# Transformer block: adaptive norms, Fourier/attention/convolution mixing, 32 routed experts, final norm

A Trainium2 kernel in Tile, and a series of changes to it. Each change is traced through the code, then its result is given.

The kernel runs 256 tokens of width 1024, held in `xs`, through modulated normalisation, a mixing stage driven by the named steps in `STEPS`, and 32 routed experts in groups of four. Weights stream through `slab` slots that `take` and `drop` account for, and small expert tiles live in pool `mo`, mostly with one slot per tag. For each expert the tensor engine gathers up to 32 tokens with the one-hot tile `fsr`, `hidden` and `project_down` (for the last expert, `hidden` and `quarters`) apply the expert, and a finished group, the last one apart, is added by `scatter` into the PSUM tiles `py`, which start out holding `xs`. `py` keeps four of the seven tag `b` banks throughout, and tokens beyond the capacity are handled by `overflow` under `tc.If`. Semaphores derived from tile accesses and waits for tile slots order the engines.

## The inputs

The reference program's inputs, by name, type and shape:

~~~text
x: float32 [1, 256, 1024]
c: float32 [1, 1024]
ctx: float32 [1, 256, 1024]
c_ctx: float32 [1024]
w_ada: float32 [1, 1024, 6144]
b_ada: float32 [1, 6144]
norm1: float32 [1, 1024]
norm2: float32 [1, 1024]
w_in: float32 [1, 1024, 2560]
w_fourier: float32 [1, 256, 256]
w_conv: float32 [1, 3, 256]
rpb: float32 [1, 8, 15, 31]
w_out: float32 [1, 1024, 1024]
w_rg: float32 [1, 1024, 4]
b_rg: float32 [1, 4]
w_re: float32 [1, 1024, 32]
b_re: float32 [1, 32]
w_gate: float32 [1, 32, 1024, 512]
w_up: float32 [1, 32, 1024, 512]
w_down: float32 [1, 32, 512, 1024]
norm_final: float32 [1024]
~~~

## The kernel

This version passes the check below. Parts that the changes do not touch are left out, as marked.

~~~python
import math
from contextlib import ExitStack
from functools import partial
from itertools import product
import numpy as np
import concourse.bass as bass
import concourse.tile as tile
from concourse import mybir
from concourse.masks import make_identity
from concourse._compat import with_exitstack
F32 = mybir.dt.float32
F32R = mybir.dt.float32r
BF16 = mybir.dt.bfloat16
I32 = mybir.dt.int32
U32 = mybir.dt.uint32
AF = mybir.ActivationFunctionType
OP = mybir.AluOpType
AX = mybir.AxisListType
PSUM = bass.MemoryType.PSUM
P = 128
D = 1024
SEQ = 256
NJ = D // P
HEADS = 8
DH = 64
GW = 64
ROWS = SEQ // GW
KW = 16
NG, EPG = 4, 8
NE = NG * EPG
DE = 512
CAP = 32
EPS = 1e-6
NEG = -1e30
OFF = 1000.0
PIECES = ((0, 0, 256), (1, 0, 256), (2, 0, 256), (3, 0, 128), (3, 128, 256))
NSLAB = 10
MIX = (0, 1, 6, 7, 2, 3, 4, 5)
ORDER = (0, 1, 4, 2, 3, 5, 6, 7)
CA = {}
# ... lines 41 to 45 left out
CA_W = _n
CB = {}
# ... lines 48 to 51 left out
CB_W = _n
STEPS = """
# ... lines 54 to 67 left out
def tile_kernel(ctx: ExitStack, tc: tile.TileContext, x, cx, small_a, small_b, b_g1, b_g2, w_ada, w_in, w_out, w_gu, w_dn, out):
    nc = tc.nc
    PE, DVE, ACT, POOL, SP = nc.tensor, nc.vector, nc.scalar, nc.gpsimd, nc.sync
    ctx.enter_context(tc.manual_schedule())
    keep = ctx.enter_context(tc.tile_pool(name="keep", bufs=1, side="left"))
    slabs = ctx.enter_context(tc.tile_pool(name="slabs", bufs=1, side="left"))
    pro = ctx.enter_context(ExitStack())
    pp = pro.enter_context(tc.tile_pool(name="pre", bufs=1, side="right"))
    ps = pro.enter_context(tc.tile_pool(name="ps", bufs=1, space=PSUM))
    def blk(i, n=P):
        return slice(i * n, (i + 1) * n)
    live = set()
    more = []
    def take(name, dt=F32):
        if more and more[-1] is None:
            more[-1] = name
            return more[0].tile([P, 4096], dt, name=name, tag="slab", bufs=1)
        assert len(live) < NSLAB, sorted(live)
        live.add(name)
        return slabs.tile([P, 4096], dt, name=name, tag="slab", bufs=NSLAB)
    def hold(name, dt=F32):
        t = take(name, dt)
        POOL.tensor_copy(t[:, 0:1], zero)
        return t
# ... lines 92 to 131 left out
    def drop(*names):
        for n in names:
            if more and more[-1] == n:
                more[-1] = None
            else:
                live.remove(n)
    xs = keep.tile([P, 2, D], F32, name="xs")
    sa = keep.tile([P, CA_W], F32, name="sa")
# ... lines 140 to 162 left out
    acc = pp.tile([P, 2048], F32, name="acc")
    pump()
    ident = keep.tile([P, P], F32, name="ident")
    make_identity(nc, ident)
    ones = keep.tile([P, P], F32, name="ones")
    DVE.memset(ones, 1.0)
    onesb = keep.tile([P, P], BF16, name="onesb")
    DVE.memset(onesb, 1.0)
    cst = keep.tile([P, 8], F32, name="cst")
# ... lines 172 to 177 left out
    iota_e = keep.tile([P, NE], F32, name="iota_e")
    POOL.iota(iota_e, pattern=[[1, NE]], base=0, channel_multiplier=0, allow_small_or_imprecise_dtypes=True)
    iota_r = keep.tile([P, CAP], F32, name="iota_r")
    POOL.tensor_scalar(iota_r, iota_e[:, 0:CAP], -OFF, None, op0=OP.add)
    trib = keep.tile([P, P], BF16, name="trib")
    POOL.tensor_scalar(trib, io_i, 0.0, None, op0=OP.is_gt)
    def inv_rms(dst, ss):
        ACT.activation(dst, ss, AF.Sqrt, bias=eps, scale=1.0 / D)
        DVE.reciprocal(dst, dst)
    def normalise(src):
        for s in range(2):
            st = pp.tile([P, 2], F32, name="st", bufs=2)
            ACT.activation(xnb[s], src[:, s, :], AF.Square, accum_out=st[:, 0:1])
            inv_rms(st[:, 1:2], st[:, 0:1])
            DVE.tensor_scalar(xnb[s], src[:, s, :], st[:, 1:2], None, op0=OP.mult)
    def transposed():
        for s in range(2):
            for h in range(2):
                pt = ps.tile([P, 4, P], F32, name="b", tag="b", bufs=8)
                for j in range(4):
                    PE.transpose(pt[:, j, :], xnb[s][:, blk(4 * h + j)], ident)
                (ACT.copy if h else DVE.tensor_copy)(ut[:, 4 * h:4 * h + 4, s * P:(s + 1) * P], pt)
    ACT.activation(sct[:, :, 0], sa[:, CA["c"]], AF.Silu)
    ACT.activation(sct[:, :, 1], sa[:, CA["cc"]], AF.Silu)
    scx = keep.tile([P, NJ], F32, name="scx")
    DVE.tensor_copy(scx, sct[:, :, 0])
    step = {}
    def at(name):
        def put(f):
            step[name] = f
            return f
        return put
    def each(form, *ranges):
        def put(f):
            for k in product(*ranges):
                step[form.format(*k)] = partial(f, *k)
            return f
        return put
    held = {}
    def bank(shape=(P, 512), key=None):
        b = ps.tile(list(shape), F32, name="b", tag="b", bufs=8)
        if key is not None:
            held[key] = b
        return b
# ... lines 222 to 240 left out
    def _(g):
        pb = bank((64, 8, 64), ("band", g))
        for i in range(8):
            ck = 8 * g + i
            PE.matmul(pb[:, i, 0:56], g8[:, 63 - ck:127 - ck], rpb3, start=True, stop=True)
    def banded(rl, g):
        src = held["band", g][:, :, 0:56].rearrange("p c (h r) -> p h r c", r=7)
        mk = sa[64 * rl:64 * rl + 64, CA["mask"]][:, 8 * g:8 * g + 8]
        DVE.tensor_tensor(bt[64 * rl:64 * rl + 64, :, :, 8 * g:8 * g + 8], src[:, :, 1 - rl:7 - rl, :],
                          mk[:, None, None, :].to_broadcast([64, HEADS, 6, 8]), OP.add)
# ... lines 251 to 256 left out
    def _(c):
        pa = bank(key=("ar", c))
        w = loaded["ada0", c].rearrange("p (j f) -> p j f", j=NJ)
        for j in range(NJ):
            for q in range(4):
                PE.matmul(pa[blk(q, 32), 0:128], sct[:, j, :], w[:, j, blk(q)], start=(j == 0), stop=(j == NJ - 1))
        drop(f"ada0_{c}")
        pump()
    @each("rq{}", range(4))
    def _(c):
        ACT.copy(rq[c % 2], held["ar", c][:, 0:128])
    def columns(key, r, n):
        pt = bank((P, n // P, P), key)
        for cb in range(n // P):
            PE.transpose(pt[:, cb, :], r[:, cb * P:(cb + 1) * P], ident)
    def column(key):
        return held[key].rearrange("p c (q r) -> p r q c", q=4)
    @each("fc{}", range(4))
    def _(c):
        columns(("fc", c), rq[c % 2], 128)
    @each("fa{}", range(4))
    def _(c):
        js = blk(c, 2)
        DVE.tensor_tensor(m1[:, :, :, js], column(("fc", c))[:, 0:2, :, 0].rearrange("p s (k c) -> p s k c", k=2),
                          b1[:, None, :, js].to_broadcast([P, 2, 2, 2]), OP.add)
        DVE.scalar_tensor_tensor(a1[:, :, js], a1[:, :, js], 1.0, sa[:, CA["n1"]][:, js][:, None, :].to_broadcast([P, 2, 2]), op0=OP.add, op1=OP.mult)
    def tokens(s):
        return slice(s * SEQ, (s + 1) * SEQ)
    @each("U{}{}", range(2), range(4))
    def _(s, c):
        for j in (2 * c, 2 * c + 1):
            u = ut[:, j, tokens(s)]
            if c == 0:
                DVE.tensor_scalar(u, u, a1[:, s, j:j + 1], sh1[:, s, j:j + 1], op0=OP.mult, op1=OP.add)
            else:
                ACT.activation(u, u, AF.Identity, bias=sh1[:, s, j:j + 1], scale=a1[:, s, j:j + 1])
    @each("H{}{}", range(2), range(4))
    def _(s, c):
        for j in (2 * c, 2 * c + 1):
            ACT.copy(uhl[0][:, j, tokens(s)], ut[:, j, tokens(s)])
    @each("L{}{}", range(2), range(4))
    def _(s, c):
        for j in (2 * c, 2 * c + 1):
            DVE.tensor_tensor(uhl[1][:, j, tokens(s)], ut[:, j, tokens(s)], uhl[0][:, j, tokens(s)].bitcast(F32), OP.subtract)
    st = slab_g[:, 1280:1284].rearrange("p (k n) -> p k n", k=2)
    @each("sq{}", range(2))
    def _(k):
        ACT.activation(xnb[k], cs[:, k, :], AF.Square, accum_out=st[:, k, 0:1])
        ACT.activation(st[:, k, 1:2], st[:, k, 0:1], AF.Sqrt, bias=eps, scale=1.0 / D)
    @each("rc{}", range(2))
    def _(k):
        DVE.reciprocal(st[:, k, 1:2], st[:, k, 1:2])
        DVE.tensor_scalar(xnb[k], cs[:, k, :], st[:, k, 1:2], None, op0=OP.mult)
    @each("y{}", range(2))
    def _(k):
        for h in range(2):
            pt = bank((P, 4, P), ("ctx", k, h))
            for j in range(4):
                PE.transpose(pt[:, j, :], xnb[k][:, blk(4 * h + j)], ident)
        if k:
            drop("c")
            pump()
    @each("z{}", range(2))
    def _(k):
        DVE.tensor_copy(ut[:, 0:4, SEQ + k * P:SEQ + (k + 1) * P], held["ctx", k, 0])
    @each("w{}", range(2))
    def _(k):
        ACT.copy(ut[:, 4:8, SEQ + k * P:SEQ + (k + 1) * P], held["ctx", k, 1])
# ... lines 325 to 335 left out
    def _(n):
        piece("ada1", n // 4, n // 2, n % 2, acc[:, blk(n % 2, D)])
    @each("e{}", range(12))
    def _(n):
        piece("ada2", n // 4, n % 8, 0, area()["acc2"])
    def sum_rows(key, a, bias=False):
        pa = bank((P, 256), key)
        for q in range(4):
            if bias:
                r = slice(32 * (q // 2), 32 * (q // 2) + 1)
                PE.matmul(pa[blk(q, 32), :], ones[r, 0:32], bq[r, blk(q % 2, 256)], start=True, stop=False)
            PE.matmul(pa[blk(q, 32), :], ones[:, 0:32], a[:, blk(q, 256)], start=not bias, stop=True)
    def area():
        f = loaded["small", 0]
        return {"dft": f[:, CB["dft"]].rearrange("p (t f) -> p t f", t=2), "bd": f[:, CB["bd"]].rearrange("p (s f) -> p s f", s=2),
                "wf": f[:, CB["wf"]].rearrange("p (m f) -> p m f", m=2), "w12": f[:, 1280:2304].rearrange("p (s m f) -> p s m f", s=2, m=2),
                "at": f[:, 512:1024].rearrange("p (m f) -> p m f", m=2), "vo": f[:, 1024:1280].rearrange("p (m f) -> p m f", m=2),
                "rg1": f[:, 2048:2304], "acc2": f[:, 2304:3328], "r2": f[:, 3328:3584], "yf": f[:, 3584:4096].rearrange("p (m f) -> p m f", m=2),
                "pt2": [f[:, blk(i, 1024)].rearrange("p (k n) -> p k n", k=4) for i in range(2)]}
    sh2 = keep.tile([P, 1, NJ], F32, name="sh2")
    a2 = keep.tile([P, 1, NJ], F32, name="a2")
    g1b, junk = acc[:, 0:D], acc[:, D:2 * D]
    wr = sa[:, CA["wr"]].rearrange("p (j f) -> p j f", j=NJ)
    lb = keep.tile([P, 40], F32, name="lb")
# ... lines 360 to 370 left out
    def _():
        DVE.tensor_tensor(a2.rearrange("p o (q c) -> p (o q) c", q=4), column("co2")[:, 0, :, :],
                          sa[:, CA["b2"]][:, 8:16].rearrange("p (q c) -> p q c", q=4), OP.add)
        DVE.scalar_tensor_tensor(a2[:, 0, :], a2[:, 0, :], 1.0, sa[:, CA["n2"]], op0=OP.add, op1=OP.mult)
        DVE.tensor_tensor(wr, wr, a2[:, 0, :, None].to_broadcast([P, NJ, 40]), OP.mult)
    @at("lb")
    def _():
        pl = bank((P, 40), "lb")
        for j in range(NJ):
            PE.matmul(pl[0:1, :], sh2[:, 0, j:j + 1], wr[:, j, :], start=(j == 0), stop=(j == NJ - 1))
# ... lines 381 to 396 left out
    def _(q):
        PE.matmul(bank((P, 256), ("sp", q)), ones[32 * q:32 * q + 1, :], area()["rg1"][32 * q:32 * q + 1, :], start=True, stop=True)
    @each("sq1{}", range(4))
    def _(q):
        ACT.copy(g1b[:, blk(q, 256)], held["sp", q])
    TERMS = ((0, 0), (0, 1), (1, 0))
# ... lines 403 to 405 left out
    def _(n):
        kind, i, c = chunks[n]
        ws = split[n] = pp.tile([P, 2, 1024], F32R, name="ws", tag="ws", bufs=3)
        ACT.copy(ws[:, 0], loaded[kind, i][:, blk(c, 1024)])
# ... lines 410 to 419 left out
    def project(i, c, outs, which=None):
# ... lines 421 to 431 left out
        for n, (_, po, (st, mv), head, tail) in enumerate(todo):
            begins = c == 0 and head and not any(po is s for s in seen)
            seen.append(po)
            PE.matmul(po, st, mv, start=begins, stop=(c == 3 and tail and not any(po is v[1] for v in todo[n + 1:])))
    XT, CT, ALL = slice(0, SEQ), slice(SEQ, 2 * SEQ), slice(0, 512)
    @each("fg{}", range(4))
    def _(c):
        if c == 0:
            bank((P, 2, SEQ), "pf"), bank((P, 2, SEQ), "pg")
        project(0, c, [[(held["pf"][:, t, :], XT, blk(t), False) for t in range(2)], [(held["pg"][:, m, :], blk(2 + m), XT, True) for m in range(2)]])
    def keys(c):
        project(1, c, [[(held["pk", m], blk(m), ALL, True)] for m in range(4)])
    def keys0(which):
        if which == 0:
            for m in range(4):
                bank((P, 512), ("pk", m))
        project(1, 0, [[(held["pk", m][:, s], blk(m), s, True) for s in (XT, CT)] for m in range(4)], which)
    each("k{}", range(1, 4))(keys)
    step["kx0"], step["k0"] = partial(keys0, 0), partial(keys0, 1)
    step["ft"] = lambda: DVE.tensor_copy(ft, held["pf"])
    step["gb"] = lambda: ACT.copy(gbt, held["pg"])
    @at("kv")
    def _():
        drop("u")
        kv = hold("kv")
        held["kt"], held["vt"] = [kv[:, blk(i, 2048)].rearrange("p (m n) -> p m n", m=4) for i in range(2)]
        pump()
    @each("kt{}", range(4))
    def _(m):
        ACT.copy(held["kt"][:, m, :], held["pk", m])
    @each("v{}", range(4))
    def _(c):
        if c == 0:
            for t in range(4):
                bank((P, 512), ("pv", t))
        project(3, c, [[(held["pv", t], ALL, blk(t), False)] for t in range(4)])
    @each("vt{}", range(4))
    def _(t):
        ACT.copy(held["vt"][:, t, :], held["pv", t])
    def pairs(i, key, c):
        if c == 0:
            for k in range(2):
                bank((P, 2, SEQ), (key, k))
        project(i, c, [[(held[key, k][:, m, :], blk(2 * k + m), XT, True) for m in range(2)] for k in range(2)])
    each("q{}", range(4))(partial(pairs, 2, "pq"))
    each("c{}", range(4))(partial(pairs, 4, "pc"))
    step["qt0"] = lambda: ACT.copy(qt[:, 0:2, :], held["pq", 0])
    step["qt1"] = lambda: DVE.tensor_copy(qt[:, 2:4, :], held["pq", 1])
    def mixed(high, j, src):
        cat = held["cat"]
        if high:
            ACT.copy(cat[:, 0, j, :], src)
        else:
            DVE.tensor_tensor(cat[:, 1, j, :], src, cat[:, 0, j, :].bitcast(F32), OP.subtract)
    @each("ch{}", range(2))
    def _(s):
        pj = bank((P, 2, 256), ("ch", s))
        for m in range(2):
            PE.matmul(pj[:, m, :], area()["bd"][:, s, :], area()["wf"][:, m, :], start=True, stop=True)
    @each("w1{}", range(2))
    def _(s):
        ACT.copy(area()["w12"][:, s], held["ch", s])
    @each("po{}", range(2))
    def _(m):
        pj = bank((P, SEQ), ("po", m))
        for t in range(2):
            PE.matmul(pj, ft[:, t, blk(m)], area()["dft"][:, t, :], start=(t == 0), stop=(t == 1))
    @each("at{}", range(2))
    def _(m):
        ACT.copy(area()["at"][:, m, :], held["po", m])
    ev, od = slice(0, 129), slice(129, 256)
    @each("fo{}", range(2))
    def _(o):
        pj = bank((P, SEQ), ("fo", o))
        for n, (m, s, c) in enumerate(((0, 0, ev), (1, 0, ev), (0, 1, od), (1, 1, od))):
            PE.matmul(pj[:, c], area()["w12"][:, s, m, blk(o)], area()["at"][:, m, c], start=(n == 0), stop=(n == 3))
    @each("fy{}", range(2))
    def _(o):
        ACT.copy(area()["vo"][:, o, 0:127], held["fo", o][:, od])
        ACT.copy(area()["yf"][:, o, ev], held["fo", o][:, ev])
    @each("fz{}", range(2))
    def _(o):
        y, v, pj = area()["yf"][:, o, :], area()["vo"][:, o, 0:127], held["fo", o]
        DVE.tensor_tensor(y[:, od], pj[:, 127:0:-1], v[:, ::-1], OP.subtract)
        DVE.tensor_tensor(y[:, 1:128], pj[:, 1:128], v, OP.add)
    each("mf{}", range(2))(lambda o: mixed(True, o, area()["yf"][:, o, :]))
    each("ml{}", range(2))(lambda o: mixed(False, o, area()["yf"][:, o, :]))
    wc = sa[:, CA["conv"]]
    step["cv0"] = lambda: ACT.copy(ct, held["pc", 0])
    @at("cv1")
    def _():
        DVE.memset(cp[:, :, 0:SEQ + 2:SEQ + 1], 0.0)
        DVE.tensor_tensor(cp[:, :, 1:SEQ + 1], held["pc", 1], ct, OP.mult)
    @each("cw{}", range(2))
    def _(m):
        z = ct[:, m, :]
        DVE.tensor_scalar(z, cp[:, m, 0:SEQ], wc[:, m:m + 1], None, op0=OP.mult)
        for i in (1, 2):
            DVE.scalar_tensor_tensor(z, cp[:, m, i:SEQ + i], wc[:, 2 * i + m:2 * i + m + 1], z, op0=OP.mult, op1=OP.add)
        DVE.tensor_tensor(z, z, gbt[:, m, :], OP.mult)
    each("cm{}", range(2))(lambda m: mixed(True, 6 + m, ct[:, m, :]))
    each("cl{}", range(2))(lambda m: mixed(False, 6 + m, ct[:, m, :]))
    pb = [[acc[:, blk(2 * i + hh, 512)] for hh in range(2)] for i in range(2)]
    mxs = pp.tile([P, 8, 4], F32, name="mx")
    @each("s{}", range(8))
    def _(u):
        m, t = divmod(u, 2)
        for hh in range(2):
            o = DH * hh
            PE.matmul(bank(key=("s", u, hh)), qt[o:o + DH, m, blk(t)], held["kt"][o:o + DH, m, :], start=True, stop=True)
    @each("X{}", range(8))
    def _(u):
        m, t = divmod(u, 2)
        for hh in range(2):
            p, s, mx = pb[t][hh], held["s", u, hh], mxs[:, 2 * (u % 4) + hh, :]
            j0 = 2 - 2 * t
            DVE.tensor_tensor_reduce(p[:, 0:256].rearrange("p (r c) -> p r c", r=4), s[:, 0:256].rearrange("p (r c) -> p r c", r=4),
                                     bt[:, 2 * m + hh, j0:j0 + 4, :], -0.125, 3.0e38, OP.add, OP.min, mx[:, 0:1])
            DVE.tensor_tensor_reduce(p[:, 256:512], s[:, 256:512], zero.to_broadcast([P, 256]), -0.125, mx[:, 0:1], OP.add, OP.min, mx[:, 1:2])
    @each("E{}", range(8))
    def _(u):
        for hh in range(2):
            p, mx = pb[u % 2][hh], mxs[:, 2 * (u % 4) + hh, :]
            ACT.activation(p, p, AF.Exp, bias=mx[:, 1:2], scale=-1.0, accum_out=mx[:, 2:3])
    @each("R{}", range(8))
    def _(u):
        mx, p = mxs[:, 2 * (u % 4):2 * (u % 4) + 2, :], pb[u % 2][0]
        DVE.reciprocal(mx[:, :, 3:4], mx[:, :, 2:3])
        DVE.tensor_scalar(p, p, mx[:, 0, 3:4], None, op0=OP.mult)
    @each("S{}", range(8))
    def _(u):
        p = pb[u % 2][1]
        ACT.activation(p, p, AF.Copy, scale=mxs[:, 2 * (u % 4) + 1, 3:4])
    @each("t{}", range(8))
    def _(u):
        for hh in range(2):
            pt = bank((P, 4, P), ("t", u, hh))
            for k in range(4):
                PE.transpose(pt[:, k, :], pb[u % 2][hh][:, blk(k)], ident)
    each("y{}_", range(8))(lambda u: DVE.tensor_copy(area()["pt2"][0][:, :, blk(u % 2)], held["t", u, 0]))
    each("z{}_", range(8))(lambda u: ACT.copy(area()["pt2"][1][:, :, blk(u % 2)], held["t", u, 1]))
    @each("p{}", range(4))
    def _(m):
        po = bank((P, SEQ), ("p", m))
        for k in range(4):
            for hh in range(2):
                PE.matmul(po[blk(hh, DH), :], held["vt"][:, k, blk(2 * m + hh, DH)], area()["pt2"][hh][:, k, :], start=(k == 0), stop=(k == 3))
    each("ph{}", range(4))(lambda m: mixed(True, 2 + m, held["p", m]))
    each("pl{}", range(4))(lambda m: mixed(False, 2 + m, held["p", m]))
    @each("m{}t{}{}", range(NJ), range(2), range(2))
# ... lines 582 to 589 left out
    def freed(*names):
        drop(*names)
        pump()
    step["dg"], step["da"] = partial(freed, "g"), partial(freed, "a")
    step["duh"], step["dkv"] = partial(freed, "uh", "ul"), partial(freed, "kv")
    step["df"], step["dcat"] = partial(freed, "f"), partial(freed, "cat")
    lg = keep.tile([P, 2, 8 + NE], F32, name="lg")
    gl, le = lg[:, :, 0:8], lg[:, :, 8:]
    ss = keep.tile([P, 4], F32, name="ss")
    mg = keep.tile([P, 2, 8], F32, name="mg")
    ig = keep.tile([P, 2, 8], U32, name="ig")
    sm = keep.tile([P, 2, 16], F32, name="sm")
    ng = keep.tile([P, 2, NG], F32, name="ng")
    me = keep.tile([P, 2, 8], F32, name="me")
    ie = keep.tile([P, 2, 8], U32, name="ie")
    oh = keep.tile([P, 2, 2, NE], F32, name="oh")
    msk = keep.tile([P, 2, NE], BF16, name="msk")
    cmb = keep.tile([P, 2, NE], F32, name="cmb")
    rk = keep.tile([P, 2, NE], F32, name="rk")
    step["tb"] = lambda: ACT.activation(rr, zero.to_broadcast([P, 2]), AF.Sqrt)
    @each("x{}{}", range(2), range(2))
    def _(t, h):
        hs = blk(h, 512)
        DVE.tensor_tensor(junk[:, hs], held["yo", t, h], g1b[:, hs], OP.mult)
        DVE.tensor_tensor(xs[:, t, hs], junk[:, hs], xs[:, t, hs], OP.add)
    @each("tx{}{}", range(2), range(2))
    def _(t, h):
        pt = bank((P, 4, P), ("tx", t, h))
        for j in range(4):
            PE.transpose(pt[:, j, :], xs[:, t, blk(4 * h + j)], ident)
    @each("sx{}{}", range(2), range(2))
    def _(t, h):
        ACT.activation(junk[:, blk(h, 512)], xs[:, t, blk(h, 512)], AF.Square, accum_out=ss[:, 2 * t + h:2 * t + h + 1])
    @each("cx{}{}", range(2), range(2))
    def _(t, h):
        if "x1t" not in held:
            held["x1t"] = pp.tile([P, NJ, SEQ], F32, name="x1t", tag="ws", bufs=3)
        DVE.tensor_copy(held["x1t"][:, 4 * h:4 * h + 4, blk(t)], held["tx", t, h])
    @each("lg{}{}", range(2), range(2))
    def _(t, h):
        if ("pl", t) not in held:
            bank((P, 40), ("pl", t))
            held["n", t] = 0
        for j in range(4 * h, 4 * h + 4):
            PE.matmul(held["pl", t], held["x1t"][:, j, blk(t)], wr[:, j, :], start=held["n", t] == 0, stop=held["n", t] == NJ - 1)
            held["n", t] += 1
    @each("rr{}", range(2))
    def _(t):
        DVE.tensor_tensor(rr[:, t:t + 1], ss[:, 2 * t:2 * t + 1], ss[:, 2 * t + 1:2 * t + 2], OP.add)
        inv_rms(rr[:, t:t + 1], rr[:, t:t + 1])
    def route(t):
        lv = le[:, t, :].rearrange("p (g e) -> p g e", g=NG)
        return [lambda: DVE.scalar_tensor_tensor(lg[:, t, :], held["pl", t], rr[:, t:t + 1], lb, op0=OP.mult, op1=OP.add),
                lambda: DVE.max(mg[:, t, :], gl[:, t, :]),
                lambda: DVE.max_index(ig[:, t, :], mg[:, t, :], gl[:, t, :]),
                lambda: DVE.tensor_tensor(ng[:, t, :], iota_e[:, 0:NG], ig[:, t, 0:1].to_broadcast([P, NG]), OP.not_equal),
                lambda: DVE.scalar_tensor_tensor(lv, ng[:, t, :, None].to_broadcast([P, NG, EPG]), NEG, lv, op0=OP.mult, op1=OP.add),
                lambda: DVE.max(me[:, t, :], le[:, t, :]),
                lambda: DVE.max_index(ie[:, t, :], me[:, t, :], le[:, t, :]),
                lambda: DVE.tensor_tensor(oh[:, t], iota_e[:, None, :].to_broadcast([P, 2, NE]), ie[:, t, 0:2, None].to_broadcast([P, 2, NE]), OP.is_equal),
                lambda: DVE.tensor_tensor(msk[:, t, :], oh[:, t, 0, :], oh[:, t, 1, :], OP.add)]
    def run(names):
        for name in names.split():
            step[name]()
    run("g8 b0 b1 Ba0 B0 Ba1")
    normalise(xs)
    run("B1")
    transposed()
    run(STEPS)
    def onehot(g, st, *ts):
        for t in ts or (slice(0, 2),):
            r = rk[:, t, 4 * g:4 * g + 4]
            n = list(st[:, t].shape)
            DVE.tensor_tensor(st[:, t], r[..., None].to_broadcast(n), iota_r[:, None, :].to_broadcast(n) if len(n) == 3 else
                              iota_r[:, None, None, :].to_broadcast(n), OP.is_equal)
        return st
    fsr = keep.tile([P, 2, 4, CAP], F32, name="fsr")
    def place(t, p):
        return [lambda: DVE.scalar_tensor_tensor(rk[:, t, :], msk[:, t, :], -OFF, p, op0=OP.mult, op1=OP.add),
                lambda: onehot(0, fsr, t),
                lambda: DVE.tensor_scalar(fsr[:, t], fsr[:, t], rr[:, t:t + 1], None, op0=OP.mult)]
    routes = route(0), route(1)
    for fs in routes:
        fs.pop(0)()
    pro.close()
    ACT.activation(sm[:, :, 3], zero.to_broadcast([P, 2]), AF.Exp)
    over = keep.tile([P, 1], I32, name="over")
    ge = keep.tile([P, 2, NG], F32, name="ge")
    more += [ctx.enter_context(tc.tile_pool(name="more", bufs=1, side="right")), None]
    pump()
    mo = ctx.enter_context(tc.tile_pool(name="mo", bufs=1, side="right", reuse_waits="tile"))
    pm = ctx.enter_context(tc.tile_pool(name="pm", bufs=1, space=PSUM))
    def mbank(shape=(P, 512), tag="b"):
        return pm.tile(list(shape), F32, name="m", tag=tag, bufs={"b": 7, "f": 1}[tag])
    py = {}
    for a, b in ((0, 512), (512, 768), (768, 1024)):
        whole = mbank((P, 2, 256)) if a else None
        for t in range(2):
            py[t, a, b] = whole[:, t, :] if a else mbank()
            PE.matmul(py[t, a, b], ident, xs[:, t, a:b], start=(t == 0 or not a), stop=False)
    pr = mbank((P, 3, NE))
    for fs in zip(*routes):
        for f in fs:
            f()
    PE.matmul(pr[:, 0, :], trib, msk[:, 0, :], start=True, stop=True)
    for i, first_ in ((1, trib), (2, onesb)):
        PE.matmul(pr[:, i, :], onesb, msk[:, 0, :], start=True, stop=False)
        PE.matmul(pr[:, i, :], first_, msk[:, 1, :], start=False, stop=True)
    for fs in zip(place(0, pr[:, 0, :]), place(1, pr[:, 1, :])):
        for f in fs:
            f()
    DVE.tensor_reduce(most, pr[:, 2, :], axis=AX.X, op=OP.max)
    for t in range(2):
        DVE.tensor_scalar(sm[:, t, 1:2], mg[:, t, 0:1], -1.0, None, op0=OP.mult)
        ACT.activation(ge[:, t, :], gl[:, t, 0:4], AF.Exp, bias=sm[:, t, 1:2], scale=1.0, accum_out=sm[:, t, 2:3])
    DVE.tensor_tensor(sm[:, :, 6:7], me[:, :, 1:2], me[:, :, 0:1], OP.subtract)
    ACT.activation(sm[:, :, 7:8], sm[:, :, 6:7], AF.Exp)
    ACT.activation(sm[:, :, 3:4], sm[:, :, 6:7], AF.Silu)
    def weights():
        DVE.tensor_scalar(over, most, float(CAP), None, op0=OP.is_gt)
        DVE.tensor_scalar(sm[:, :, 8:9], sm[:, :, 7:8], 1.0, None, op0=OP.add)
        DVE.tensor_tensor(sm[:, :, 8:9], sm[:, :, 8:9], sm[:, :, 2:3], OP.mult)
        DVE.reciprocal(sm[:, :, 10:11], sm[:, :, 8:9])
        DVE.tensor_tensor(sm[:, :, 11:12], sm[:, :, 10:11], sm[:, :, 7:8], OP.mult)
        DVE.tensor_tensor(oh, oh, sm[:, :, 10:12, None].to_broadcast([P, 2, 2, NE]), OP.mult)
        DVE.tensor_tensor(cmb, oh[:, :, 0, :], oh[:, :, 1, :], OP.add)
    state = {}
    def group(g):
        st = fst if g == 0 else onehot(g, mo.tile([P, 2, 4, CAP], F32, name="st"))
        if g:
            DVE.tensor_tensor(fsr, st, rr[:, :, None, None].to_broadcast([P, 2, 4, CAP]), OP.mult)
        state[g] = [st, None, None]
    def weighted(g):
        sw = mo.tile([P, 2, 4, CAP], F32, name="sw", tag="sw")
        POOL.tensor_tensor(sw, state[g][0], cmb[:, :, 4 * g:4 * g + 4, None].to_broadcast([P, 2, 4, CAP]), OP.mult)
        return sw
    def turned(g, sw):
        pg = mbank((P, 2, P))
        for t in range(2):
            PE.transpose(pg[:, t, :], sw[:, t], ident)
        state[g][1] = mo.tile([P, 2, P], F32, name="sl", tag="sl")
        ACT.copy(state[g][1], pg)
        return pg
    def gathered(e):
        pg = mbank((P, 256))
        for t in range(2):
            for q in range(4):
                PE.matmul(pg[32 * q:32 * q + 32, :], fsr[:, t, e % 4, :], xs[:, t, blk(q, 256)], start=(t == 0), stop=(t == 1))
        gt = mo.tile([P, 256], F32, name="gt", tag="gt")
        (DVE.tensor_copy if e == 0 else ACT.copy)(gt, pg)
        return gt
    def placed(e, gt):
        pt = mbank((P, 2, 4, CAP))
        for c in range(2):
            PE.transpose(pt[:, c], gt[:, blk(c)], ident)
        dst = xg[:, e % 4].rearrange("p (q c) n -> p c q n", c=2)
        for v, op, src in ((a2, OP.mult, pt), (sh2, OP.add, dst)):
            w = v.rearrange("p o (q c) -> p (o c) q", c=2)[..., None].to_broadcast([P, 2, 4, CAP])
            DVE.tensor_tensor(dst, src, w, op)
    def scatter(g):
        _, sl, yg = state[g]
        for (t, a, b), p in py.items():
            PE.matmul(p, sl[:, t, :], yg[:, a:b], start=False, stop=False)
    def hidden(e, between={}):
        wgu = [loaded[f"gu{h}", e].rearrange("p (s j f) -> p s j f", s=2, j=4) for h in range(2)]
        pg = mbank((P, 2, P))
        for j in range(NJ):
            for q in range(4):
                PE.matmul(pg[32 * q:32 * q + 32], xg[:, e % 4, j, :], wgu[j // 4][:, :, j % 4, q * P:(q + 1) * P],
                          start=(j == 0), stop=(j == NJ - 1))
            if j % 4 == 3:
                drop(f"gu{j // 4}_{e}")
                pump()
            for f in between.get(j, ()):
                f()
        sg = mo.tile([P, P], F32, name="sg", tag="sg", bufs=2)
        ACT.activation(sg, pg[:, 0, :], AF.Silu)
        hh = mo.tile([P, P], F32, name="hh", bufs=2)
        DVE.tensor_tensor(hh, pg[:, 1, :], sg, OP.mult)
        for f in between.get(NJ, ()):
            f()
        pt = mbank((P, P))
        PE.transpose(pt, hh, ident)
        ht = mo.tile([P, P], F32, name="ht")
        DVE.tensor_copy(ht, pt)
        for f in between.get(NJ + 1, ()):
            f()
        return ht
    def project_down(e, ht, yg, i):
        wdn = loaded["dn", e].rearrange("p (q k f) -> p q k f", q=4, k=4)
        pd = mbank((P, 256))
        for k in range(4):
            for q in range(4):
                PE.matmul(pd[32 * q:32 * q + 32, :], ht[:, 32 * k:32 * k + 32], wdn[:, q, k, :], start=(k == 0), stop=(k == 3))
        drop(f"dn_{e}")
        pump()
        for q in range(4):
            rows = blk(q, 32)
            DVE.tensor_tensor(yg[blk(i, 32), blk(q, 256)], pd[rows, :], g2q[rows, :], OP.mult)
    def upto(e):
        got = {}
        def fetch():
            got["gt"] = gathered(e + 1)
        def put():
            placed(e + 1, got["gt"])
        if e in (15, NE - 1):
            return hidden(e)
        return hidden(e, {NJ: [fetch], NJ + 1: [put]})
    def expert(e):
        g, i = divmod(e, 4)
        ht = upto(e)
        if i == 2 and g < NE // 4 - 1:
            group(g + 1)
        if i == 0:
            if g not in (0, 4):
                scatter(g - 1)
            state[g][2] = mo.tile([P, D], F32, name="yg", tag="yg")
        project_down(e, ht, state[g][2], i)
        if i == 1:
            state[g][1] = weighted(g)
        if i == 2:
            pg = turned(g, state[g][1])
            if e > NE - 4:
                for q in range(4):
                    (ACT.copy if q % 2 else DVE.tensor_copy)(sl1[blk(q, 32)], pg[blk(3, 32)])
    def gain_rows():
        for h in range(2):
            pb = mbank((P, 4, P))
            for j in range(4):
                PE.matmul(pb[:, j, :], sa[:, CA["nf"]][:, 4 * h + j:4 * h + j + 1].to_broadcast([P, P]), ident, start=True, stop=True)
            ACT.copy(nfb[:, blk(h, 512)], pb)
    def gate_rows():
        for q in range(4):
            pb = mbank((P, 256))
            PE.matmul(pb, ones[32 * q:32 * q + 1, :], rg[32 * q:32 * q + 1, :], start=True, stop=True)
            ACT.copy(g2b[:, blk(q, 256)], pb)
    def overflow():
        late = mo.tile([P, 2, NE], F32, name="late")
        DVE.scalar_tensor_tensor(late, rk, CAP - OFF - 0.5, cmb, op0=OP.is_gt, op1=OP.mult)
        for t in range(2):
            xt = mo.tile([P, D], F32, name="xt", tag="yg")
            DVE.tensor_scalar(xt, xs[:, t, :], rr[:, t:t + 1], None, op0=OP.mult)
            xf = mo.tile([P, NJ, P], F32, name="xf", tag="xg")
            for j in range(NJ):
                pt = mbank((P, P), "f")
                PE.transpose(pt, xt[:, blk(j)], ident)
                DVE.tensor_scalar(xf[:, j, :], pt, a2[:, 0, j:j + 1], sh2[:, 0, j:j + 1], op0=OP.mult, op1=OP.add)
            for e in range(NE):
                gu = w_gu[e].rearrange("h p (s j f) -> p h s j f", s=2, j=4)
                dn = w_dn[e].rearrange("p (q k f) -> p q k f", q=4, k=4)
                for k in range(4):
                    pg = mbank((P, 2, P), "f")
                    for s in range(2):
                        w = mo.tile([P, NJ, P], F32, name="fw", tag="yg")
                        for h in range(2):
                            POOL.dma_start(w[:, 4 * h:4 * h + 4, :], gu[:, h, s, :, blk(k)])
                        for j in range(NJ):
                            PE.matmul(pg[:, s, :], w[:, j, :], xf[:, j, :], start=(j == 0), stop=(j == NJ - 1))
                    sg = mo.tile([P, P], F32, name="fs", tag="sg", bufs=2)
                    ACT.activation(sg, pg[:, 0, :], AF.Silu)
                    DVE.tensor_tensor(sg, pg[:, 1, :], sg, OP.mult)
                    for q in range(4):
                        wd = mo.tile([P, 256], F32, name="fd", tag="sw")
                        POOL.dma_start(wd, dn[:, q, k, :])
                        pd = mbank((P, 256), "f")
                        PE.matmul(pd, sg, wd, start=True, stop=True)
                        y = mo.tile([P, 256], F32, name="fy", tag="sl")
                        DVE.tensor_scalar(y, pd, late[:, t, e:e + 1], None, op0=OP.mult)
                        pd = mbank((P, 256), "f")
                        PE.matmul(pd, ones[32 * q:32 * q + 1, :], rg[32 * q:32 * q + 1, :], start=True, stop=True)
                        DVE.tensor_tensor(y, y, pd, OP.mult)
                        p = py[(t, 0, 512) if q < 2 else (t, 256 * q, 256 * q + 256)]
                        PE.matmul(p[:, blk(q, 256)] if q < 2 else p, ident, y, start=False, stop=False)
    def tokens():
        return mo.tile([P, 4, NJ, CAP], F32, name="xg", tag="xg")
    fst = mo.tile([P, 2, 4, CAP], F32, name="st")
    xg = tokens()
    group(0)
    placed(0, gathered(0))
    g2q = mo.tile([P, 256], F32, name="g2q")
    pq = mbank((P, 256))
    for q in range(4):
        PE.matmul(pq[blk(q, 32), :], ones[32 * q:32 * q + 1, 0:32], rg[32 * q:32 * q + 1, :], start=True, stop=True)
    ACT.copy(g2q, pq)
    onehot(0, fst)
    weights()
    for e in range(NE - 4):
        expert(e)
        if e == 15:
            scatter(3)
            n_over = nc.values_load(over[0:1, 0:1], min_val=0, max_val=1)
            with tc.If(n_over > 0):
                overflow()
            xg = tokens()
            placed(e + 1, gathered(e + 1))
    g = NE // 4 - 1
    expert(NE - 4)
    fin = take("fin")
    g2b, nfb = fin[:, 0:D], fin[:, D:2 * D]
    junk, sl1 = fin[:, 2 * D:2 * D + 512], fin[:, 2 * D + 512:2 * D + 768].rearrange("p (t n) -> p t n", t=2)
    gate_rows()
    expert(NE - 3)
    gain_rows()
    expert(NE - 2)
    _, sl, yg = state[g]
    e = NE - 1
    fs = mo.tile([P, 8, 2], F32, name="fst")
    n = 3 * CAP
    def group_add(k):
        (t, a, b), p = list(py.items())[k]
        PE.matmul(p, sl[0:n, t, :], yg[0:n, a:b], start=False, stop=False)
    ht = hidden(e, {3: [partial(group_add, k) for k in (0, 1, 2)], 6: [partial(group_add, 3)], 7: [partial(group_add, k) for k in (4, 5)]})
    py = {(t, a): p for (t, a, b), p in py.items()}
    yg1 = mo.tile([P, D], F32, name="yg1", tag="yg")
    ACT.activation(fs[:, 7, :], zero.to_broadcast([P, 2]), AF.Sqrt)
    wdn = loaded["dn", e].rearrange("p (q k f) -> p q k f", q=4, k=4)
    def quarters(q, a, b):
        cs = slice(256 * q + a, 256 * q + b)
        pd = mbank((P, b - a))
        for k in range(4):
            PE.matmul(pd[blk(k, 32), :], ht[:, blk(k, 32)], wdn[:, q, k, a:b], start=True, stop=True)
        DVE.tensor_tensor(yg1[:, cs], pd, g2b[:, cs], OP.mult)
    def add(q, a, b):
        p0 = (0, 0, 512, 768)[q]
        cs = slice(256 * q + a, 256 * q + b)
        full = q > 0 and b == 256
        for t in range(2):
            PE.matmul(py[t, p0][:, cs.start - p0:cs.stop - p0], sl1[:, t, :], yg1[:, cs], start=False, stop=(full and (t == 1 or q < 2)))
    def squares(q):
        p0 = (0, 0, 512, 768)[q]
        cs = slice(p0, 256 * q + 256)
        for t in range(2):
            ACT.activation(junk[:, 0:cs.stop - p0], py[t, p0], AF.Square, accum_out=fs[:, q, t:t + 1])
    quarters(*PIECES[0])
    quarters(*PIECES[1])
# ... lines 925 to 928 left out
    squares(1)
    add(*PIECES[2])
    quarters(*PIECES[4])
    squares(2)
    add(*PIECES[3])
    add(*PIECES[4])
    for t in range(2):
        DVE.tensor_tensor(xs[:, t, 0:512], py[t, 0], nfb[:, 0:512], OP.mult)
    DVE.tensor_tensor(fs[:, 4, :], fs[:, 1, :], fs[:, 2, :], OP.add)
    DVE.tensor_scalar(fs[:, 4, :], fs[:, 4, :], 1.0 / D, EPS, op0=OP.mult, op1=OP.add)
    squares(3)
    for t in range(2):
        ACT.activation(fs[:, 5, t:t + 1], fs[:, 3, t:t + 1], AF.Sqrt, bias=fs[:, 4, t:t + 1], scale=1.0 / D)
    DVE.reciprocal(fs[:, 6, :], fs[:, 5, :])
    drop(f"dn_{e}")
    a, b = 512, 768
    r = [fs[:, 6, t:t + 1] for t in range(2)]
    DVE.tensor_scalar(xs[:, 0, 0:a], xs[:, 0, 0:a], r[0], None, op0=OP.mult)
    SP.dma_start(out[blk(0), 0:a], xs[:, 0, 0:a])
    ACT.activation(xs[:, 1, 0:a], xs[:, 1, 0:a], AF.Copy, scale=r[1])
    ACT.dma_start(out[blk(1), 0:a], xs[:, 1, 0:a])
    for t in range(2):
        for c in (a, b):
            DVE.scalar_tensor_tensor(xs[:, t, c:c + 256], py[t, c], r[t], nfb[:, c:c + 256], op0=OP.mult, op1=OP.mult)
        SP.dma_start(out[blk(t), a:], xs[:, t, a:])
def _constants():
    n = np.arange(SEQ)
    th = 2.0 * np.pi * ((n[:, None] * n[None, :]) % SEQ) / SEQ
    dft = np.concatenate([np.cos(th)[:, 0:129], np.sin(th)[:, 1:128]], axis=1).reshape(2, P, 256).transpose(1, 0, 2).reshape(P, 512)
    m = np.arange(64)
    ph = 2.0 * np.pi * ((m[:, None] * m[None, :]) % 64) / 64
    scale = 1.0 / math.sqrt(SEQ * 64)
    bd = np.zeros((P, 2, P))
    for i in range(2):
        s = slice(64 * i, 64 * i + 64)
        bd[s, 0, s] = np.cos(ph) * scale
        bd[s, 1, s] = -np.sin(ph) * scale
    cols = np.arange(GW)
    start = np.clip(cols - KW // 2, 0, GW - KW)
    valid = (cols[None, :] >= start[:, None]) & (cols[None, :] < start[:, None] + KW)
    mask = np.tile(np.where(valid, 0.0, NEG), (2, 1))
    g8 = np.zeros((P, P))
    for i in range(3):
        for r in range(31):
            g8[32 * i + r, 78 - r] = 8.0
    f = np.float32
    return dft.astype(f), bd.reshape(P, 256).astype(f), mask.astype(f), g8.astype(f)
def _columns(v):
    return v.reshape(-1, P).T
def kernel(**inputs):
    import concourse.bacc as _bacc
# ... lines 980 to 992 left out
    w_out = a["w_out"][0].reshape(NJ, P, D)[list(MIX)].reshape(2, 4, P, D).transpose(0, 2, 1, 3).reshape(2, P, 4096)
    gu = np.stack([a["w_gate"][0].reshape(NE, 2, 4, P, DE), a["w_up"][0].reshape(NE, 2, 4, P, DE)], axis=2)
    w_gu = gu.transpose(0, 1, 4, 2, 3, 5).reshape(NE, 2, P, 4096)
    w_dn = a["w_down"][0].reshape(NE, 4, P, 4, 256).transpose(0, 2, 3, 1, 4).reshape(NE, P, 4096)
    sa = np.zeros((P, CA_W), np.float32)
    sa[:, CA["c"]] = _columns(a["c"][0])
# ... lines 999 to 1022 left out
    args = [nc.dram_tensor(f"in_{k}", v.shape, _mybir.dt.from_np(v.dtype), kind="ExternalInput").ap() for k, v in named.items()]
    args.append(nc.dram_tensor("out_y", (SEQ, D), F32, kind="ExternalOutput").ap())
    with _tile.TileContext(nc) as tc:
        tile_kernel(tc, *args)
    r = _run(nc, [{f"in_{k}": v for k, v in named.items()}], core_ids=[0])
    return r.results[0]["out_y"].reshape(1, SEQ, D)
~~~

## The check

Each version is built for the chip and then run in the instruction-level simulator with its race detector on. The run must end, and the outputs must be finite and agree with the reference within bounds. A version can fail by a data race (a PSUM bank conflict among them), a semaphore race, a deadlock, NaN or inf, wrong values, a read of memory that it has not written, or a refusal by the build. The simulator fills memory that was never written with NaN and refuses most reads of bytes that still belong to an earlier tile. Tile gives a tile its slot at its first write; tiles of one tag take their slots in the order in which the code first writes them, while other ready work may be reordered; a deadlock over slots is found when the kernel is built.

## Change 1, to the kernel above

~~~diff
--- before.py
+++ after.py
@@ -672,7 +672,6 @@
     for fs in routes:
         fs.pop(0)()
     pro.close()
-    ACT.activation(sm[:, :, 3], zero.to_broadcast([P, 2]), AF.Exp)
     over = keep.tile([P, 1], I32, name="over")
     ge = keep.tile([P, 2, NG], F32, name="ge")
     more += [ctx.enter_context(tc.tile_pool(name="more", bufs=1, side="right")), None]
@@ -699,14 +698,13 @@
         for f in fs:
             f()
     DVE.tensor_reduce(most, pr[:, 2, :], axis=AX.X, op=OP.max)
-    for t in range(2):
-        DVE.tensor_scalar(sm[:, t, 1:2], mg[:, t, 0:1], -1.0, None, op0=OP.mult)
-        ACT.activation(ge[:, t, :], gl[:, t, 0:4], AF.Exp, bias=sm[:, t, 1:2], scale=1.0, accum_out=sm[:, t, 2:3])
-    DVE.tensor_tensor(sm[:, :, 6:7], me[:, :, 1:2], me[:, :, 0:1], OP.subtract)
-    ACT.activation(sm[:, :, 7:8], sm[:, :, 6:7], AF.Exp)
-    ACT.activation(sm[:, :, 3:4], sm[:, :, 6:7], AF.Silu)
     def weights():
         DVE.tensor_scalar(over, most, float(CAP), None, op0=OP.is_gt)
+        for t in range(2):
+            DVE.tensor_scalar(sm[:, t, 1:2], mg[:, t, 0:1], -1.0, None, op0=OP.mult)
+            ACT.activation(ge[:, t, :], gl[:, t, 0:4], AF.Exp, bias=sm[:, t, 1:2], scale=1.0, accum_out=sm[:, t, 2:3])
+        DVE.tensor_tensor(sm[:, :, 6:7], me[:, :, 1:2], me[:, :, 0:1], OP.subtract)
+        ACT.activation(sm[:, :, 7:8], sm[:, :, 6:7], AF.Exp)
         DVE.tensor_scalar(sm[:, :, 8:9], sm[:, :, 7:8], 1.0, None, op0=OP.add)
         DVE.tensor_tensor(sm[:, :, 8:9], sm[:, :, 8:9], sm[:, :, 2:3], OP.mult)
         DVE.reciprocal(sm[:, :, 10:11], sm[:, :, 8:9])
@@ -794,24 +792,29 @@
             placed(e + 1, got["gt"])
         if e in (15, NE - 1):
             return hidden(e)
-        return hidden(e, {NJ: [fetch], NJ + 1: [put]})
+        if e == 0:
+            return hidden(e, {NJ: [fetch], NJ + 1: [put]})
+        fetch()
+        return hidden(e, {2: [put]})
     def expert(e):
         g, i = divmod(e, 4)
         ht = upto(e)
-        if i == 2 and g < NE // 4 - 1:
-            group(g + 1)
         if i == 0:
             if g not in (0, 4):
                 scatter(g - 1)
             state[g][2] = mo.tile([P, D], F32, name="yg", tag="yg")
         project_down(e, ht, state[g][2], i)
         if i == 1:
+            if g == 0:
+                weights()
             state[g][1] = weighted(g)
         if i == 2:
             pg = turned(g, state[g][1])
             if e > NE - 4:
                 for q in range(4):
                     (ACT.copy if q % 2 else DVE.tensor_copy)(sl1[blk(q, 32)], pg[blk(3, 32)])
+        if i == 2 and g < NE // 4 - 1:
+            group(g + 1)
     def gain_rows():
         for h in range(2):
             pb = mbank((P, 4, P))
@@ -872,7 +875,6 @@
         PE.matmul(pq[blk(q, 32), :], ones[32 * q:32 * q + 1, 0:32], rg[32 * q:32 * q + 1, :], start=True, stop=True)
     ACT.copy(g2q, pq)
     onehot(0, fst)
-    weights()
     for e in range(NE - 4):
         expert(e)
         if e == 15:
~~~

The change drops two activation-only ACT calls, moves the routing-weight arithmetic into `weights()` and calls that in the second expert, from expert 1 on issues `fetch()` before `hidden(e)` and `put` inside it, and calls `group(g + 1)` after `turned`. Two things are to be checked: whether `fsr` holds the group of expert `e + 1` at every `fetch()`, and whether `cmb` and `over` are written before every reader.

`group(g + 1)` rewrites `fsr` and now runs last in expert 4g + 2. That expert's own `fetch()` has by then read column 3 of the old `fsr` through `gathered(4g + 3)`; the `fetch()` of expert 4g + 3 reads column 0 of the new one. Expert 15 fetches nothing, and `gathered(16)` follows it, with group 4 written in expert 14. `put` at step 2 of `hidden(e)` writes `xg[:, (e + 1) % 4]` while the matmuls read `xg[:, e % 4]`, so the two never meet. Every gather sees its own group.

`weights()` runs once, in expert 1, directly before `weighted(0)`. It writes `over` first and `cmb` last, from `most`, `mg`, `gl`, `me` and `oh`, all computed ahead of expert 0. The readers of `cmb` are the eight `weighted` calls and `overflow`; `over` is read by `nc.values_load` after expert 15. The dropped activations wrote only column 3 of `sm`, and `weights()` uses columns 1, 2, 6, 7, 8, 10 and 11. Each reader follows its writer.

Verdict: it passes the check.

Result: the version passed the check.

## Change 2, on top of change 1

~~~diff
--- before.py
+++ after.py
@@ -892,8 +892,15 @@
     gate_rows()
     expert(NE - 3)
     gain_rows()
+    _, sl, yg = state[g]
+    sw = mo.tile([P, 2, 4, CAP], F32, name="sw", tag="sw")
+    for i in range(4):
+        POOL.tensor_tensor(sw[:, :, i, :], state[g][0][:, :, 3, :], cmb[:, :, NE - 1:NE].to_broadcast([P, 2, CAP]), OP.mult)
+    pg = mbank((P, 2, P))
+    for t in range(2):
+        PE.transpose(pg[:, t, :], sw[:, t], ident)
+    ACT.copy(sl1, pg)
     expert(NE - 2)
-    _, sl, yg = state[g]
     e = NE - 1
     fs = mo.tile([P, 8, 2], F32, name="fst")
     n = 3 * CAP
~~~

The change builds `sl1` before `expert(NE - 2)` from a new `sw` tile holding the last expert's weights four times, and unpacks `state[g]` there rather than after that expert. Two things are to be checked: whether the `sw` from `weighted(g)` has had its last read when the new `sw` takes the slot, and whether the unpacked `sl` is the transposed tile that `group_add` needs.

Tag `sw` of pool `mo` has one slot (`bufs=1`). `weighted(7)` writes a `sw` in expert 29, and the transposes that read it stand in `turned(7)`, inside `expert(NE - 2)`, which is expert 30. The inserted block wants a second `sw` before that expert.

The second tile's first write is the inserted `POOL.tensor_tensor`, with 0 of 1 slots free. The slot comes back only after `turned(7)` has transposed the first `sw` into its own `pg`. That `pg` has tag `b`, and so has the inserted `pg`, which stands earlier. Tiles of one tag are first written in code order, so `turned(7)` waits for the inserted transposes, these wait for the `POOL` write, and that waits for the slot. The circle is closed.

A second fault lies in the unpacking: `state[7][1]` is still what `weighted(7)` returned, because `turned` binds the transposed tile later. `group_add` would read the untransposed `sw`, which holds the slot even longer. The build meets the circle before any value is computed.

Verdict: it deadlocks.

Result: the version deadlocked.

~~~text
DeadlockException: Deadlock detected!
Tile sw_21469 (needed by I-21470, InstTensorTensor from kernel.py::898) is waiting for a slot of tag 'sw' (without tag= or offset=, a tile's tag is its name) of pool 'mo' (bufs=1); all of that tag's slots are held by sw_21455.
If the tiles on a line above must be live at the same time, raise bufs= for their tag or give some of them another tag.
  line 1034, in kernel: with _tile.TileContext(nc) as tc:
~~~

## Change 3, on top of change 1

~~~diff
--- before.py
+++ after.py
@@ -727,7 +727,6 @@
             PE.transpose(pg[:, t, :], sw[:, t], ident)
         state[g][1] = mo.tile([P, 2, P], F32, name="sl", tag="sl")
         ACT.copy(state[g][1], pg)
-        return pg
     def gathered(e):
         pg = mbank((P, 256))
         for t in range(2):
@@ -809,10 +808,7 @@
                 weights()
             state[g][1] = weighted(g)
         if i == 2:
-            pg = turned(g, state[g][1])
-            if e > NE - 4:
-                for q in range(4):
-                    (ACT.copy if q % 2 else DVE.tensor_copy)(sl1[blk(q, 32)], pg[blk(3, 32)])
+            turned(g, state[g][1])
         if i == 2 and g < NE // 4 - 1:
             group(g + 1)
     def gain_rows():
~~~

The change makes `turned` return nothing and removes the copies from its PSUM tile `pg` into `sl1` that ran in `expert(NE - 2)`. Two things are to be checked: whether `state[g][1]` still holds the transposed `sl` when `scatter` and `group_add` read it, and whether every part of `sl1` that `add` reads has been written by then.

`turned` still allocates the `sl` tile, binds it to `state[g][1]` and fills it with `ACT.copy(state[g][1], pg)`. It runs in expert 4g + 2. `scatter(g)` reads the tile in expert 4(g + 1), or after expert 15 for group 3, and the next `turned` takes the single `sl` slot later still. For group 7 the unpacking follows `expert(NE - 2)`, so `group_add` reads rows 0 to 95 of the transposed tile. This place holds.

`sl1` is a view of `fin`, columns 2560 to 2815. `gate_rows` fills columns 0 to 1023 through `g2b`, `gain_rows` fills 1024 to 2047 through `nfb`, and `squares` writes `junk`, 2048 to 2559. The columns of `sl1` were filled by the removed copies, one per block of 32 rows.

`add` uses `sl1[:, t, :]`, all 128 rows, as the stationary operand. `fin` sits in a `slab` slot that served weight tiles of earlier experts, and in these columns the bytes still belong to one of them. The read is refused; a chip would multiply the last expert's output by old weights.

Verdict: it reads memory that it has not written, or goes out of bounds.

Result: the version read memory that it had not written, or went out of bounds.

~~~text
RuntimeError: Attempt to read data for sbuf tensor fin_21364 (id: 3162) accessed memory that's potentially conflicting with
  - gu1_28_21002 (line 87, id: 3131)
~~~

## Change 4, on top of change 1

~~~diff
--- before.py
+++ after.py
@@ -698,6 +698,11 @@
         for f in fs:
             f()
     DVE.tensor_reduce(most, pr[:, 2, :], axis=AX.X, op=OP.max)
+    g2q = mo.tile([P, 256], F32, name="g2q")
+    pq = mbank((P, 256))
+    for q in range(4):
+        PE.matmul(pq[blk(q, 32), :], ones[32 * q:32 * q + 1, 0:32], rg[32 * q:32 * q + 1, :], start=True, stop=True)
+    ACT.copy(g2q, pq)
     def weights():
         DVE.tensor_scalar(over, most, float(CAP), None, op0=OP.is_gt)
         for t in range(2):
@@ -720,20 +725,17 @@
     def weighted(g):
         sw = mo.tile([P, 2, 4, CAP], F32, name="sw", tag="sw")
         POOL.tensor_tensor(sw, state[g][0], cmb[:, :, 4 * g:4 * g + 4, None].to_broadcast([P, 2, 4, CAP]), OP.mult)
-        return sw
-    def turned(g, sw):
         pg = mbank((P, 2, P))
         for t in range(2):
             PE.transpose(pg[:, t, :], sw[:, t], ident)
         state[g][1] = mo.tile([P, 2, P], F32, name="sl", tag="sl")
         ACT.copy(state[g][1], pg)
-        return pg
     def gathered(e):
         pg = mbank((P, 256))
         for t in range(2):
             for q in range(4):
                 PE.matmul(pg[32 * q:32 * q + 32, :], fsr[:, t, e % 4, :], xs[:, t, blk(q, 256)], start=(t == 0), stop=(t == 1))
-        gt = mo.tile([P, 256], F32, name="gt", tag="gt")
+        gt = mo.tile([P, 256], F32, name="gt", tag="sw")
         (DVE.tensor_copy if e == 0 else ACT.copy)(gt, pg)
         return gt
     def placed(e, gt):
@@ -768,7 +770,7 @@
             f()
         pt = mbank((P, P))
         PE.transpose(pt, hh, ident)
-        ht = mo.tile([P, P], F32, name="ht")
+        ht = mo.tile([P, P], F32, name="ht", bufs=2)
         DVE.tensor_copy(ht, pt)
         for f in between.get(NJ + 1, ()):
             f()
@@ -807,12 +809,7 @@
         if i == 1:
             if g == 0:
                 weights()
-            state[g][1] = weighted(g)
-        if i == 2:
-            pg = turned(g, state[g][1])
-            if e > NE - 4:
-                for q in range(4):
-                    (ACT.copy if q % 2 else DVE.tensor_copy)(sl1[blk(q, 32)], pg[blk(3, 32)])
+            weighted(g)
         if i == 2 and g < NE // 4 - 1:
             group(g + 1)
     def gain_rows():
@@ -869,11 +866,6 @@
     xg = tokens()
     group(0)
     placed(0, gathered(0))
-    g2q = mo.tile([P, 256], F32, name="g2q")
-    pq = mbank((P, 256))
-    for q in range(4):
-        PE.matmul(pq[blk(q, 32), :], ones[32 * q:32 * q + 1, 0:32], rg[32 * q:32 * q + 1, :], start=True, stop=True)
-    ACT.copy(g2q, pq)
     onehot(0, fst)
     for e in range(NE - 4):
         expert(e)
@@ -892,8 +884,15 @@
     gate_rows()
     expert(NE - 3)
     gain_rows()
+    _, sl, yg = state[g]
+    sw = mo.tile([P, 2, 4, CAP], F32, name="sw", tag="sw")
+    for i in range(4):
+        POOL.tensor_tensor(sw[:, :, i, :], state[g][0][:, :, 3, :], cmb[:, :, NE - 1:NE].to_broadcast([P, 2, CAP]), OP.mult)
+    pg = mbank((P, 2, P))
+    for t in range(2):
+        PE.transpose(pg[:, t, :], sw[:, t], ident)
+    ACT.copy(sl1, pg)
     expert(NE - 2)
-    _, sl, yg = state[g]
     e = NE - 1
     fs = mo.tile([P, 8, 2], F32, name="fst")
     n = 3 * CAP
~~~

The change computes `g2q` earlier, merges `turned` into `weighted`, puts `gt` under tag `sw`, gives `ht` two buffers, and builds `sl1` from its own `sw` before `expert(NE - 2)`. Two things are to be checked: whether each `gt` or `sw` has had its last read before the next takes their shared slot, and whether `state[g]`, unpacked before `expert(NE - 2)`, already holds the final `sl`.

`gt` ([P, 256]) and `sw` ([P, 2, 4, 32]) are both 1 KiB per partition and share one slot. In each expert from 1 on that gathers, `fetch()` writes `gt` and `put` transposes it at step 2 of `hidden`. When i is 1, `weighted` then writes `sw` and transposes it within the same call. Expert 0 fetches and places inside `hidden`, and `gathered(16)` follows expert 15. The inserted `sw` is transposed at once, before expert 30 fetches. Every tile's readers stand ahead of the next tile's first write, so no wait turns back on itself. The one `sl` slot is taken in expert 4g + 1, behind the `scatter(g - 1)` that reads the earlier tile.

`weighted(7)` runs in expert 29 and binds `state[7][1]` to the copied `sl`. No later call rebinds `state[7]`, so the unpacking gets the final `sl` and the `yg` whose rows 64 to 95 expert 30 still adds before `group_add`. The inserted block holds expert 31's weights four times, and `ACT.copy(sl1, pg)` fills all 128 rows. In `mo`, dropping tag `gt` frees 1 KiB and the second `ht` costs 512 bytes.

Verdict: it passes the check.

Result: the version passed the check.

## Change 5, to the kernel above

~~~diff
--- before.py
+++ after.py
@@ -786,7 +786,7 @@
         for q in range(4):
             rows = blk(q, 32)
             DVE.tensor_tensor(yg[blk(i, 32), blk(q, 256)], pd[rows, :], g2q[rows, :], OP.mult)
-    def upto(e):
+    def upto(e, also={}):
         got = {}
         def fetch():
             got["gt"] = gathered(e + 1)
@@ -794,24 +794,24 @@
             placed(e + 1, got["gt"])
         if e in (15, NE - 1):
             return hidden(e)
-        return hidden(e, {NJ: [fetch], NJ + 1: [put]})
-    def expert(e):
+        return hidden(e, {NJ: [fetch], NJ + 1: [put]} | also)
+    def expert(e, also={}):
         g, i = divmod(e, 4)
-        ht = upto(e)
+        ht = upto(e, also)
         if i == 2 and g < NE // 4 - 1:
             group(g + 1)
         if i == 0:
             if g not in (0, 4):
                 scatter(g - 1)
             state[g][2] = mo.tile([P, D], F32, name="yg", tag="yg")
-        project_down(e, ht, state[g][2], i)
-        if i == 1:
-            state[g][1] = weighted(g)
         if i == 2:
             pg = turned(g, state[g][1])
             if e > NE - 4:
                 for q in range(4):
                     (ACT.copy if q % 2 else DVE.tensor_copy)(sl1[blk(q, 32)], pg[blk(3, 32)])
+        project_down(e, ht, state[g][2], i)
+        if i == 1:
+            state[g][1] = weighted(g)
     def gain_rows():
         for h in range(2):
             pb = mbank((P, 4, P))
@@ -889,8 +889,7 @@
     junk, sl1 = fin[:, 2 * D:2 * D + 512], fin[:, 2 * D + 512:2 * D + 768].rearrange("p (t n) -> p t n", t=2)
     gate_rows()
     expert(NE - 3)
-    gain_rows()
-    expert(NE - 2)
+    expert(NE - 2, {3: [gain_rows]})
     _, sl, yg = state[g]
     e = NE - 1
     fs = mo.tile([P, 8, 2], F32, name="fst")
@@ -898,7 +897,11 @@
     def group_add(k):
         (t, a, b), p = list(py.items())[k]
         PE.matmul(p, sl[0:n, t, :], yg[0:n, a:b], start=False, stop=False)
-    ht = hidden(e, {3: [partial(group_add, k) for k in (0, 1, 2)], 6: [partial(group_add, 3)], 7: [partial(group_add, k) for k in (4, 5)]})
+    for k in range(6):
+        group_add(k)
+    def warm():
+        PE.matmul(mbank((P, 256), "f"), ident, g2q, start=True, stop=True)
+    ht = hidden(e, {4: [warm], 5: [warm], 6: [warm], NJ: [warm]})
     py = {(t, a): p for (t, a, b), p in py.items()}
     yg1 = mo.tile([P, D], F32, name="yg1", tag="yg")
     ACT.activation(fs[:, 7, :], zero.to_broadcast([P, 2]), AF.Sqrt)
@@ -941,15 +944,15 @@
         ACT.activation(fs[:, 5, t:t + 1], fs[:, 3, t:t + 1], AF.Sqrt, bias=fs[:, 4, t:t + 1], scale=1.0 / D)
     DVE.reciprocal(fs[:, 6, :], fs[:, 5, :])
     drop(f"dn_{e}")
+    r = [fs[:, 6, t:t + 1] for t in range(2)]
     a, b = 512, 768
-    r = [fs[:, 6, t:t + 1] for t in range(2)]
     DVE.tensor_scalar(xs[:, 0, 0:a], xs[:, 0, 0:a], r[0], None, op0=OP.mult)
     SP.dma_start(out[blk(0), 0:a], xs[:, 0, 0:a])
     ACT.activation(xs[:, 1, 0:a], xs[:, 1, 0:a], AF.Copy, scale=r[1])
     ACT.dma_start(out[blk(1), 0:a], xs[:, 1, 0:a])
     for t in range(2):
-        for c in (a, b):
-            DVE.scalar_tensor_tensor(xs[:, t, c:c + 256], py[t, c], r[t], nfb[:, c:c + 256], op0=OP.mult, op1=OP.mult)
+        DVE.scalar_tensor_tensor(xs[:, t, b:], py[t, b], r[t], nfb[:, b:], op0=OP.mult, op1=OP.mult)
+        DVE.tensor_scalar(xs[:, t, a:b], xs[:, t, a:b], r[t], None, op0=OP.mult)
         SP.dma_start(out[blk(t), a:], xs[:, t, a:])
 def _constants():
     n = np.arange(SEQ)
~~~

The change runs `turned` before `project_down`, `gain_rows` inside `hidden`, and `group_add` before the last `hidden`, adds `warm` matmuls, and scales columns 512 to 768 of `xs` in place at the end. Two things are to be checked: whether `gain_rows` can get tag `b` slots while `py` and `pg` are held, and whether `xs[:, t, a:b]` holds the `nfb`-weighted sum before that scaling.

Tag `b` has 7 banks: `py` holds 4 and the `pg` of `hidden(30)` holds 1, which leaves 2. `gain_rows`, at step 3, takes two `pb` tiles, each filled by four matmuls and read by one `ACT.copy` into `nfb`. The tiles of expert 29 have readers that stand earlier and need nothing from `gain_rows`, so their banks come free, and `fetch` has a free bank once `nfb` is copied. This place holds.

The weighting by `nfb` into `xs` covers `xs[:, t, 0:512]`, from `py[t, 0]`. Columns 768 to 1023 come from `py[t, b]`. For 512 to 767 the old loop read `py[t, c]` with c = 512, and that read is gone. The last addition into `py[t, 512]` is `add(*PIECES[2])`; from there on every line is printed, and only `squares(2)` reads that bank, writing to `junk` and `fs`.

So `DVE.tensor_scalar(xs[:, t, a:b], ...)` scales the residual that went into the experts, without their output and without `nfb`. These 256 of 1024 columns leave the kernel wrong.

Verdict: it gives wrong values.

Result: the version gave wrong values.

~~~text
output 0 (1, 256, 1024): relative error 4.009e-01 (under 2e-2 is asked for); farthest at (0, 143, 577): 0.5726612210273743 for -7.744499206542969
~~~
